# A change to a kernel

A Trainium2 kernel in raw Bass. Each change is traced through the code before it is run; then its result is given, and at the end why.

## The inputs

From the reference program:

~~~python
D_MODEL = 1024
BATCH = 1
SEQ = 512
DEPTH = 2
CTX_LEN = 256
GRID_W = 64
N_EVEN = (DEPTH + 1) // 2
N_ODD = DEPTH // 2
N_MOD = 9
D_FF = 2816
NORM_EPS = 1e-6
NEG_INF = -1e30
ROPE_BASE = 10000.0
NA_HEADS = 8
NA_HD = 64
NA_WIN_H = 8
NA_WIN_W = 16
NA_QB_W = 16
NA_KB_W = NA_QB_W + NA_WIN_W
NA_PROJ = 3 * NA_HEADS * NA_HD
DN_HEADS = 4
DN_DK = 128
DN_DV = 128
DN_CONV = 5
DN_CHUNK = 64
DN_QKV = DN_HEADS * (2 * DN_DK + DN_DV)
DN_PROJ = DN_QKV + DN_HEADS * DN_DV + 4 * DN_HEADS
EVEN_PROJ = NA_PROJ + DN_PROJ
EVEN_MIX_W = NA_HEADS * NA_HD + DN_HEADS * DN_DV
SWA_HEADS = 16
SWA_KV_HEADS = 4
SWA_HD = 64
SWA_WINDOW = 128
SWA_BLOCK = 128
ODD_PROJ = (SWA_HEADS + 2 * SWA_KV_HEADS) * SWA_HD
ODD_MIX_W = SWA_HEADS * SWA_HD
kernel_name = "hybrid_na_deltanet_swa_prefix_dit"
_drawn_inputs = setup_inputs
def setup_inputs(seed: int = 0) -> dict:
    key = jax.random.key(seed)
    ks = jax.random.split(key, 20)
    f32 = jnp.float32
    def nrm(k, shape, fan_in, gain=1.0):
        return jax.random.normal(k, shape, f32) * (gain * fan_in ** -0.5)
    dt = jnp.exp(jax.random.uniform(ks[14], (N_EVEN, 2, DN_HEADS), f32, math.log(1e-3), math.log(1e-1)))
    return {
        "x": jax.random.normal(ks[0], (BATCH, SEQ, D_MODEL), f32),
        "c": jax.random.normal(ks[1], (BATCH, D_MODEL), f32),
        "ctx": jax.random.normal(ks[2], (BATCH, CTX_LEN, D_MODEL), f32),
        "c_ctx": jax.random.normal(ks[3], (D_MODEL,), f32),
        "ada_w": nrm(ks[4], (DEPTH, D_MODEL, N_MOD * D_MODEL), D_MODEL, 0.5),
        "ada_b": 0.02 * jax.random.normal(ks[5], (DEPTH, N_MOD * D_MODEL), f32),
        "norm_g": 1.0 + 0.02 * jax.random.normal(ks[6], (DEPTH, 3, D_MODEL), f32),
        "ffn_w_up": nrm(ks[7], (DEPTH, 2, D_MODEL, 2 * D_FF), D_MODEL),
        "ffn_w_down": nrm(ks[8], (DEPTH, 2, D_FF, D_MODEL), D_FF),
        "even_w_in": nrm(ks[9], (N_EVEN, D_MODEL, EVEN_PROJ), D_MODEL),
        "even_w_out": nrm(ks[10], (N_EVEN, EVEN_MIX_W, D_MODEL), EVEN_MIX_W),
        "na_rpb": 0.1 * jax.random.normal(ks[11], (N_EVEN, NA_HEADS, 2 * NA_WIN_H - 1, 2 * NA_WIN_W - 1), f32),
        "dn_conv_w": nrm(ks[12], (N_EVEN, DN_CONV, DN_QKV), DN_CONV),
        "dn_a_log": jnp.log(jax.random.uniform(ks[13], (N_EVEN, 2, DN_HEADS), f32, 1.0, 16.0)),
        "dn_dt_bias": dt + jnp.log(-jnp.expm1(-dt)),
        "dn_norm_w": 1.0 + 0.02 * jax.random.normal(ks[15], (N_EVEN, DN_DV), f32),
        "odd_w_in": nrm(ks[16], (N_ODD, D_MODEL, ODD_PROJ), D_MODEL),
        "odd_w_out": nrm(ks[17], (N_ODD, ODD_MIX_W, D_MODEL), ODD_MIX_W),
        "swa_sink": jax.random.normal(ks[18], (N_ODD, SWA_HEADS), f32),
        "final_norm_g": 1.0 + 0.02 * jax.random.normal(ks[19], (D_MODEL,), f32),
    }
def setup_inputs(seed=0):
    import zlib
    import numpy as np
    out = dict(_drawn_inputs(seed))
    spreads = {}
    factors = {'norm_g': 7.243,
     'na_rpb': 23.609,
     'dn_norm_w': 8.0,
     'swa_sink': 8.0,
     'final_norm_g': 8.127}
    for name, (base, spread) in spreads.items():
        noise = np.random.default_rng([zlib.crc32(name.encode()), seed]).standard_normal(out[name].shape)
        drawn = base * np.exp(spread * noise) if base else spread * noise
        out[name] = __import__('jax').numpy.asarray(drawn.astype(out[name].dtype))
    for name, factor in factors.items():
        out[name] = (out[name] * factor).astype(out[name].dtype)
    return out
~~~

## The kernel

This version passes the check below. Parts that the changes do not touch are left out, as marked.

~~~python
import numpy as np
import concourse.bass as bass
from concourse import mybir
from contextlib import ExitStack
D = 1024
T_LAT, T_CTX = 512, 256
T = T_LAT + T_CTX
P = 128
KD = D // P
DEPTH = 2
N_MOD = 9
D_FF = 2816
FFC = D_FF // P
PARTS = [8, 7, 7]
EPS = 1e-6
LAT, CTX = (0, T_LAT), (T_LAT, T)
NA_HEADS, DN_HEADS, SWA_HEADS, SWA_KV = 8, 4, 16, 4
HD = 64
GRID_W, ROWS = 64, T_LAT // 64
NA_PROJ = 3 * NA_HEADS * HD
DN_QKV = DN_HEADS * 3 * P
CONV = 5
RAW_SLOTS, SPLIT_SLOTS = 4, 3
ADA_SPLIT = 4
ADA_FIRST = 7
NEG = -1e30
def segments(layer, f):
    return [LAT] if (layer, f) == (DEPTH - 1, 1) else [LAT, CTX]
def ffn_products(layer, f):
    items = []
    j = 0
    for part, n in enumerate(PARTS):
        for c in range(n):
            items += [("gate", layer, f, part, c, j), ("up", layer, f, part, c, j)]
            j += 1
        items += [("down", layer, f, part, i) for i in range(KD)]
    return items
def insert_before(items, match, extra):
    at = next(i for i, x in enumerate(items) if x[:len(match)] == match)
    return items[:at] + extra + items[at:]
def ada_products(layer, terms):
    return [("ada", layer, t, q) for t in terms for q in range(ADA_SPLIT)]
def spread(items, extra, first=0, last=None):
    last = len(items) if last is None else last
    at = [first + (last - first) * (i + 1) // (len(extra) + 1) for i in range(len(extra))]
    out = []
    for i, x in enumerate(items + [None]):
        out += [e for e, a in zip(extra, at) if a == i]
        out += [x] if x is not None else []
    return out
# ... lines 51 to 64 left out
SCAN = [[4, 5, 0, 1, 2, 3], [5, 4, 3, 2, 1, 0]]
STEPS = T // P
LEVELS = 7
def attention_products(layer, units, values_before):
    items = [("S", u, a) for u in units[:2] for a in range(2)]
    for u in units:
        items += values_before.get(u, []) + [("PT", u)]
        items += [("S", u + 2, a) for a in range(2) if u + 2 <= units[-1]]
        items.append(("O", u))
        if last_of_block(u):
            items.append(("Y", block_of(u)))
    return items
def block_of(u):
    return u // 4 if u < 24 else 6 + (u - 24) // 8
def last_of_block(u):
    return u % 4 == 3 if u < 24 else (u - 24) % 8 == 7
def even_products():
    s = [("norm", 1)]
    s += [("proj", 0, w, i) for w in ("dq", "dk", "dv") for i in range(4)] + [("proj", 0, "ab", 0)]
    s += [("proj", 0, "z", i) for i in range(4)]
    norms = [("l2", w, i) for w in ("dq", "dk") for i in range(4)]
    for i, x in enumerate([("proj", 0, w, i) for w in ("nq", "nk", "nv") for i in range(4)]):
        s += [x] + norms[i:i + 1]
    s += [("cum",)]
    both = lambda kind, *r: [(kind, r[0], d, *r[1:]) for d in range(2)]
    def inverse(st):
        out = both("dnA", st) + both("dnT", st)
        for k in range(1, LEVELS):
            out += both("dnN", st, k) + both("dnY", st, k) + (both("dnX", st, k) if k < LEVELS - 1 else [])
        return out
    ada = ada_products(1, range(N_MOD))
    share = -(-len(ada) // STEPS)
    s += inverse(0)
    for st in range(STEPS):
        scan = both("dnV", st) + (both("dnK", st) if st else []) + both("dnU", st) + both("dnO", st)
        mine, ada = ada[:share], ada[share:]
        if st < STEPS - 1:
            s += spread(spread(inverse(st + 1), mine), scan)
        else:
            s += spread(scan, mine)
    s += [("dny", t) for t in range(STEPS)]
    before = {4 * jb: [("vt", 0, jb)] for jb in range(4)}
    before[0] = [("vt", 0, 4)] + before[0]
    s += attention_products(0, list(range(24)), before)
    return s + [("out", 0, i) for i in range(KD)]
def odd_products():
    s = [("norm", 4)]
    order = [("proj", 1, w, i) for w, n in (("k", 2), ("q", 8)) for i in range(n)]
    for i, x in enumerate(order):
        s.append(x)
        if i:
            s.append(("rope", i - 1))
        if i == 1:
            s += [("proj", 1, "v", 0), ("proj", 1, "v", 1)]
    s += [("rope", len(order) - 1), ("vt", 1, 0), ("vt", 1, 1)]
    s += attention_products(1, list(range(24, 56)), {})
    return s + [("out", 1, i) for i in range(KD)]
RESIDUAL = ("down", "out")
def weight_slots(items):
    out = []
    for x in items:
        if x[0] in ("gate", "up", "out", "proj"):
            out.append((x, KD, 16 if x[2] == "ab" else P))
        elif x[0] == "down":
            out.append((x, PARTS[x[3]], P))
    return out
def build(nc, a, out, items):
    f32, f32r = mybir.dt.float32, mybir.dt.float32r
    ALU, ACT = mybir.AluOpType, mybir.ActivationFunctionType
# ... lines 134 to 139 left out
    norm_no = {x: i for i, x in enumerate([x for x in items if x[0] == "norm"])}
# ... lines 141 to 156 left out
    final = norm_items[-1]
    with ExitStack() as ctx:
        def sb(name, shape, dt=f32):
            return ctx.enter_context(nc.sbuf_tensor(name, shape, dt))
        def sem(name):
            return ctx.enter_context(nc.semaphore(name))
# ... lines 163 to 171 left out
        mod = sb("mod", [P, DEPTH, N_MOD, KD, 2])
        mean_w = sb("mean_w", [P, P])
        ones_w = sb("ones_w", [P, P])
        ident = sb("ident", [P, P])
# ... lines 176 to 179 left out
        sq = [sb(f"sq{i}", [P, T]) for i in range(2)]
        sumsq = sb("sumsq", [P, T])
        std = sb("std", [P, T])
# ... lines 183 to 185 left out
        def region(name):
            guard = ExitStack()
            return guard, lambda n, shape, dt=f32: guard.enter_context(nc.sbuf_tensor(n, shape, dt))
        guard_u, ub = region("u")
        uh = ub("uh", [P, KD, T], f32r)
        ul = ub("ul", [P, KD, T], f32r)
# ... lines 192 to 206 left out
        ab, decay, beta, gc, eg, nbe, kdec, egl = (db(n, [P, STEPS, 16 if n == "ab" else 8])
                                               for n in ("ab", "g", "beta", "gc", "eg", "nbe", "kdec", "egl"))
# ... lines 209 to 234 left out
        dE, dEM, dEQ, dA, dAT, dQS = ([wb(f"{n}{i}", [P, 4, P]) for i in range(4)] for n in ("dE", "dEM", "dEQ", "dA", "dAT", "dQS"))
# ... lines 236 to 241 left out
        scratch = nc.dram_tensor("spill", (16, P, T), f32, kind="Internal").ap()
        toeplitz = nc.dram_tensor("toeplitz", (16, NA_HEADS, 15, 48), f32, kind="Internal").ap()
        bias_hbm = nc.dram_tensor("bias_hbm", (3, NA_HEADS, ROWS, 16, ROWS, 32), f32, kind="Internal").ap()
        psum = ctx.enter_context(nc.psum_tensor("psum", [P, 4096], f32))
        x_loaded, c_loaded, const_loaded = sem("x_loaded"), sem("c_loaded"), sem("const_loaded")
        raw_loaded = [sem(f"raw_loaded{i}") for i in range(RAW_SLOTS)]
        start_loaded = [sem(f"start_loaded{i}") for i in range(ADA_FIRST)]
        ada_loaded = sem("ada_loaded")
        hi_split, lo_split = sem("hi_split"), sem("lo_split")
        product_done = sem("product_done")
        sc_ready, eps_set = sem("sc_ready"), sem("eps_set")
        ada_evacuated, mod_ready = sem("ada_evacuated"), sem("mod_ready")
        squared, sq_summed, std_ready, rstd_ready = sem("squared"), sem("sq_summed"), sem("std_ready"), sem("rstd_ready")
        normed, u_hi, u_lo = sem("normed"), sem("u_hi"), sem("u_lo")
        silu_done, glu_done, a_hi, a_lo = sem("silu_done"), sem("glu_done"), sem("a_hi"), sem("a_lo")
        h_updated = sem("h_updated")
        (conv_centre, conv_tap, convolved, staged, l2_squared, l2_std, l2_inv, l2_done, ab_read, gate_chain, gates_ready,
         cum_read, cum_scaled) = (sem(n) for n in
            "conv_centre conv_tap convolved staged l2_squared l2_std l2_inv l2_done ab_read gate_chain gates_ready cum_read cum_scaled".split())
        (dif_done, decay_ready, em_ready, eq_ready, lmat_done, a_ready, at_ready, qk_ready, x1_ready, y1_ready, n_ready, y_ready,
         x_ready, vb_ready, kd_ready, r_ready, qs_ready, vn_ready, s_ready, o_part, o_ready) = (sem("dn_" + n) for n in
            "dif_done decay_ready em_ready eq_ready lmat_done a_ready at_ready qk_ready x1_ready y1_ready n_ready y_ready x_ready vb_ready kd_ready r_ready qs_ready vn_ready s_ready o_part o_ready".split())
        (o_squared, o_summed, o_std, o_inv, o_normed, z_loaded0, z_loaded1, dny_read, dny_hi, dny_lo) = (sem("dn_" + n) for n in
# ... lines 265 to 275 left out
        out_ready, out_stored = sem("out_ready"), [sem(f"out_stored{i}") for i in range(2)]
        def work(x):
            return 2 * (x[1] % 2) + x[2]
        def group(x):
            return 2 * x[1] + x[2]
        def released(x):
# ... lines 282 to 327 left out
        tenants, before = {}, {}
# ... lines 329 to 332 left out
        def banks_of(x):
            return psum[:, 512 * place[x][0]:512 * sum(place[x])]
        def segs_of(x):
            if x[0] in ("gate", "up", "down"):
                return segments(x[1], x[2])
            if x[0] == "norm":
                return [LAT] if x[1] >= 5 else [LAT, CTX]
            return [LAT] if x[:2] == ("out", 1) or x[:3] == ("proj", 1, "q") else [LAT, CTX]
        def x_before(*match):
            at = next(i for i, x in enumerate(items) if x[:len(match)] == match)
            return [y for y in items[:at] if y[0] in RESIDUAL][-1]
        CONSTS = 16 * 8
        def gate_term(x):
            return 5 if x[0] == "out" else 3 * (2 * x[2]) + 2
        def u_source(x):
            return norm_no[[y for y in norm_items if number[y] < number[x]][-1]]
# ... lines 349 to 370 left out
        def width(u):
            return P * len(attention(u, 0)[2])
        def prob(u, a_):
            return (prob_e if u < 24 else prob_o)[2 * (u % 2) + a_]
        def probT(u):
            return (probT_e if u < 24 else probT_o)[:, 0:2 * width(u) // P, :]
        def otok(b):
            return (otok_e if b < 6 else otok_o)[b % 2]
        def tile_of(u):
            return u % 4 if u < 24 else (u - 24) % KD
        def y_target(t, b):
            if b < 4:
                return t[:, 0:4, 0:T_LAT].rearrange("p k (r c) -> p k r c", c=GRID_W)[:, :, :, 16 * b:16 * b + 16]
            if b < 6:
                return t[:, 0:4, T_LAT + P * (b - 4):T_LAT + P * (b - 4) + P]
            return t[:, :, P * (b - 6):P * (b - 6) + P]
        def y_source(pair, b):
            if b < 4:
                return pair[:, 0:4 * P].rearrange("p (k r c) -> p k r c", k=4, c=16)
            return pair[:, 0:(4 if b < 6 else KD) * P].rearrange("p (k q) -> p k q", q=P)
        def per_head(t, tile, d):
            return t[:, tile, 4 * d:4 * d + 4].unsqueeze(2).to_broadcast([P, 4, P])
        def over_heads(m):
            return masks[:, m, :].unsqueeze(1).to_broadcast([P, 4, P])
        v_cols = lambda f: sq[f // 2][:, 2 * P * (f % 2):2 * P * (f % 2) + 2 * P]
        l2_items = list(no.get("l2", {}))
        rope_items = [x for x in odd_no if x[2] in ("k", "q")]
        rope_no = rope_items.index
        o_part_no = {x: j for j, x in enumerate(
            [x for x in items if x[0] == "dnO" and not (SCAN[1 - x[2]].index(SCAN[x[2]][x[1]]) > x[1])])}
        y_tmp = lambda t: cacc[t % 2][:, 0:4 * P].rearrange("p (k q) -> p k q", q=P)
        def l2_after(x):
            if not l2_items:
                return None
            at = number[x]
            ahead = [j for j, y in enumerate(l2_items) if number[y] == at + 4]
            return ahead[0] if ahead else None
        U, STRICT, LEVEL = [0, 1], [2, 3], [4, 4 + LEVELS]
        def pair4(pair, half):
            return pair[:, 512 * half:512 * half + 512].rearrange("p (h s) -> p h s", s=P)
        block = ctx.enter_context(nc.Block())
        @block.sync
        def _(sp):
# ... lines 414 to 418 left out
            sp.dma_start(ones_w[:, :], a["ones_w"]).then_inc(const_loaded, 16)
            sp.dma_start(ident[:, :], a["ident"]).then_inc(const_loaded, 16)
            sp.dma_start(rows[:, :], a["rows"].to_broadcast([P, 40])).then_inc(const_loaded, 16)
            sp.dma_start(conv_w[:, :, :], a["conv_w"]).then_inc(const_loaded, 16)
            sp.dma_start(dn_w[:, :], a["dn_w"]).then_inc(const_loaded, 16)
            nada = 0
            windows = [(o, r, hd) for o in range(3) for r in range(ROWS) for hd in range(NA_HEADS)]
            def table(c):
                sp.dma_start(toeplitz[c], a["rpb"][:, :, 15 - c:63 - c]).then_inc(table_made, 16)
            def window(o, r, hd):
                sp.dma_start(bias_hbm[o, hd, r], toeplitz[:, hd, ROWS - 1 - r:2 * ROWS - 1 - r, 16 - 8 * o:48 - 8 * o]) \
                    .then_inc(bias_made, 16)
            def load_bias(u):
                jb, i = divmod(u, 4)
                sp.dma_start(bias[u % 2][:, :, :], bias_hbm[[0, 1, 1, 2][jb], 2 * i:2 * i + 2]
                             .rearrange("h r c a k -> (r c) h (a k)")).then_inc(bias_loaded[u % 2], 16)
            for x in items:
# ... lines 436 to 459 left out
                if x == ("proj", 0, "dq", 0):
                    sp.wait_ge(h_updated, KD * len(PARTS))
                    sp.dma_start(masks[:, :, :], a["masks"]).then_inc(masks_loaded, 16)
                if x[0] == "dny":
# ... lines 464 to 472 left out
                if x[0] == "vt" and x == ("vt", 0, 4):
                    sp.wait_ge(dny_lo, STEPS)
                    for w in range(3):
                        sp.dma_start(nqkv[:, w, :, :], scratch[4 + 4 * w:8 + 4 * w].rearrange("k p t -> p k t")) \
# ... lines 477 to 484 left out
                if x == ("proj", 1, "k", 0):
                    sp.wait_ge(h_updated, res_no[x_before("proj", 1)] + 1)
                    for dst, src in ((rope_c, "rope_c"), (rope_s, "rope_s"), (rope_p, "rope_p"), (wmask, "wmask")):
                        sp.dma_start(dst[(slice(None),) * len(dst.shape)], a[src]).then_inc(rope_loaded, 16)
            for i in range(KD):
                sp.wait_ge(out_ready, i + 1)
                sp.dma_start(out[i], sq[i % 2][:, 0:T_LAT]).then_inc(out_stored[i % 2], 16)
            for i in range(2):
                sp.wait_ge(out_stored[i], 16 * KD // 2)
        @block.gpsimd
        def _(pool):
            nc.gpsimd.memset(eps[:, :], EPS).then_inc(eps_set, 1)
            done = [0]
            def split_up_to(n_slots):
                while done[0] < min(n_slots, len(slots)):
                    n = done[0]
                    _, k, w = slots[n]
                    pool.wait_ge(hi_split, n + 1)
                    nc.gpsimd.tensor_tensor(wl[n % SPLIT_SLOTS][:, 0:k * w], raw[n % RAW_SLOTS][:, 0:k * w],
                                            wh[n % SPLIT_SLOTS][:, 0:k * w].bitcast(f32), ALU.subtract).then_inc(lo_split, 1)
                    done[0] += 1
            for x in items:
                split_up_to(sum(number[y] <= number[x] + 2 for y, _, _ in slots))
                if x[0] == "dnA":
                    d, n, b = x[2], group(x), work(x)
                    pool.wait_ge(decay_ready, n + 1)
                    if n == 0:
                        pool.wait_ge(masks_loaded, 16)
                    nc.gpsimd.tensor_tensor(dEM[b][:, :, :], dE[b][:, :, :], over_heads(STRICT[d]), ALU.mult).then_inc(em_ready, 1)
                    nc.gpsimd.tensor_tensor(dEQ[b][:, :, :], dE[b][:, :, :], over_heads(U[d]), ALU.mult).then_inc(eq_ready, 1)
                elif x[0] == "dnT":
                    d, n, b = x[2], group(x), work(x)
                    pool.wait_ge(a_ready, n + 1)
                    nc.gpsimd.tensor_tensor(dX[b][:, :, :], dA[b][:, :, :], over_heads(LEVEL[d]), ALU.mult).then_inc(x1_ready, 1)
                    pool.wait_ge(at_ready, n + 1)
                    pool.wait_ge(eq_ready, n + 1)
                    nc.gpsimd.tensor_tensor(dY[b][:, :, :], dAT[b][:, :, :], over_heads(LEVEL[1 - d]), ALU.mult).then_inc(y1_ready, 1)
                elif x == ("dny", 0):
                    for t in range(STEPS):
                        if t < 2:
                            pool.wait_ge(o_ready, 2 * STEPS)
                            pool.wait_ge(spilled_by[t], 16 * 8)
                        if t >= 2:
                            pool.wait_ge(o_summed, t - 1)
                        nc.gpsimd.tensor_tensor(cacc[t % 2][:, 0:4 * P], o_acc[:, t, :], o_acc[:, t, :], ALU.mult).then_inc(o_squared, 1)
                elif x[0] == "vt" and x[1] == 0 and x[2] < 4:
                    jb = x[2]
                    pool.wait_ge(na_loaded, 48)
                    pool.wait_ge(product_done, number[("vt", 0, jb - 1 if jb else 4)] + 1)
                    c0 = [0, 8, 24, 32][jb]
                    for f in range(4):
# ... lines 536 to 538 left out
                elif x[0] == "S" and x[1] < 16 and x[2] == 0:
                    u = x[1]
                    pool.wait_ge(bias_loaded[u % 2], 16 * (u // 2 + 1))
                    if u == 0:
                        pool.wait_ge(m8_loaded, 16)
                    b = bias[u % 2][:, :, :]
                    nc.gpsimd.tensor_scalar(b, b, float(HD) ** 0.5, None, ALU.mult).then_inc(bias_scaled, 1)
                    pool.wait_ge(bias_scaled, u + 1)
                    nc.gpsimd.tensor_tensor(b, b, m8[:, [0, 1, 1, 2][u // 4], :].unsqueeze(1).to_broadcast([P, 2, 2 * P]),
                                            ALU.add).then_inc(bias_ready, 1)
        @block.scalar
        def _(act):
            done = [0]
            def split_up_to(n_slots):
                while done[0] < min(n_slots, len(slots)):
                    n = done[0]
                    _, k, w = slots[n]
                    act.wait_ge(raw_loaded[n % RAW_SLOTS], 16 * (n // RAW_SLOTS + 1))
                    if n >= SPLIT_SLOTS:
                        act.wait_ge(product_done, number[slots[n - SPLIT_SLOTS][0]] + 1)
                    nc.scalar.activation(wh[n % SPLIT_SLOTS][:, 0:k * w], raw[n % RAW_SLOTS][:, 0:k * w],
                                         ACT.Copy).then_inc(hi_split, 1)
                    done[0] += 1
            def square(m, i):
                k = KD * m + i
                if k >= 2:
                    act.wait_ge(sq_summed, k - 1)
                nc.scalar.activation(sq[i % 2][:, :], h[:, i, :], ACT.Square).then_inc(squared, 1)
            act.wait_ge(c_loaded, 16)
            nc.scalar.activation(ada_tmp[:, :, :], sc[:, :, :], ACT.Sigmoid).then_inc(sc_ready, 1)
# ... lines 569 to 572 left out
            for x in items:
                i = number[x]
                split_up_to(sum(number[y] <= i + 2 for y, _, _ in slots))
                if x[0] == "norm":
# ... lines 577 to 579 left out
                    if m:
                        act.wait_ge(rstd_ready, m)
                    nc.scalar.activation(std[:, 0:last], banks_of(x)[:, 0:last], ACT.Sqrt,
                                         bias=eps[:, :]).then_inc(std_ready, 1)
                    if x != final:
                        layer, s = x[1] // 3, x[1] % 3
                        for k in range(KD):
                            act.wait_ge(normed, KD * m + k + 1)
                            for v, (lo, hi) in enumerate(segs_of(x)):
                                ins = nc.scalar.activation(uh[:, k, lo:hi], sq[k % 2][:, lo:hi], ACT.Identity,
                                                           bias=mod[:, layer, 3 * s, k, v:v + 1])
                            ins.then_inc(u_hi, 1)
                elif x[0] == "gate":
                    g = glu_no[x[1:]]
                    last = segs_of(x)[-1][1]
                    act.wait_ge(product_done, i + 1)
                    if g >= 2:
                        act.wait_ge(glu_done, g - 1)
                    nc.scalar.activation(sg[g % 2][:, 0:last], banks_of(x)[:, 0:last], ACT.Silu).then_inc(silu_done, 1)
# ... lines 599 to 632 left out
                elif x[0] == "l2":
                    j = no["l2"][x]
                    act.wait_ge(product_done, i + 1)
                    if j:
                        act.wait_ge(l2_inv, j)
                    nc.scalar.activation(std[:, :], banks_of(x)[:, 0:T], ACT.Sqrt, bias=eps[:, :]).then_inc(l2_std, 1)
                elif x[0] == "cum":
                    act.wait_ge(ab_read, 1)
# ... lines 641 to 645 left out
                    nc.scalar.activation(ea[:, :], rows[:, 0:8], ACT.Exp).then_inc(gate_chain, 1)
                    nc.scalar.activation(beta[:, :, :], ab[:, :, 8:16], ACT.Sigmoid).then_inc(gate_chain, 1)
                    act.wait_ge(product_done, i + 1)
                    nc.scalar.activation(eg[:, :, :], banks_of(x)[:, 0:48].rearrange("p (t c) -> p t c", c=8), ACT.Exp)
# ... lines 650 to 675 left out
                elif x[0] == "dny":
                    t = x[1]
                    if t == 0:
                        act.wait_ge(o_summed, STEPS)
                        nc.scalar.activation(oss[:, :, :], oss[:, :, :], ACT.Sqrt, bias=eps[:, :], scale=1.0 / P).then_inc(o_std, 1)
                    act.wait_ge(dny_read, t + 1)
                    nc.scalar.activation(uh[:, 4:8, P * t:P * t + P], y_tmp(t), ACT.Copy).then_inc(dny_hi, 1)
                elif x[0] == "vt":
                    act.wait_ge(product_done, i + 1)
# ... lines 685 to 728 left out
                if x[0] in ("proj", "l2") and l2_after(x) is not None:
                    j = l2_after(x)
                    act.wait_ge(convolved, 12)
                    if j >= 2:
                        act.wait_ge(product_done, number[l2_items[j - 2]] + 1)
                    nc.scalar.activation(sq[j % 2][:, :], dqkv[:, j // 4, j % 4, :], ACT.Square).then_inc(l2_squared, 1)
                if x in squares:
                    act.wait_ge(h_updated, res_no[x] + 1)
                    square(*squares[x])
        @block.vector
        def _(dve):
            dve.wait_ge(sc_ready, 1)
            nc.vector.tensor_tensor(sc[:, :, :], sc[:, :, :], ada_tmp[:, :, :], ALU.mult).then_inc(sc_ready, 1)
            dve.wait_ge(const_loaded, CONSTS)
            def add_square(m, i):
                k = KD * m + i
                dve.wait_ge(squared, k + 1)
                if i == 0:
                    nc.vector.tensor_copy(sumsq[:, :], sq[0][:, :]).then_inc(sq_summed, 1)
                else:
                    dve.wait_ge(sq_summed, k)
                    nc.vector.tensor_tensor(sumsq[:, :], sumsq[:, :], sq[i % 2][:, :], ALU.add).then_inc(sq_summed, 1)
            def low_part(m, k, x):
                layer, s = x[1] // 3, x[1] % 3
                dve.wait_ge(u_hi, KD * m + k + 1)
                for v, (lo, hi) in enumerate(segs_of(x)):
                    ins = nc.vector.scalar_tensor_tensor(out=ul[:, k, lo:hi], in0=sq[k % 2][:, lo:hi],
                                                         scalar=mod[:, layer, 3 * s, k, v:v + 1],
                                                         in1=uh[:, k, lo:hi].bitcast(f32), op0=ALU.add, op1=ALU.subtract)
                ins.then_inc(u_lo, 1)
            for i in range(KD):
                add_square(0, i)
            for x in items:
                i = number[x]
                if x[0] == "ada":
                    n, t, two = ada_no[x], x[2], slice(2 * x[3], 2 * x[3] + 2)
                    spread_out = lambda v: v.unsqueeze(2).to_broadcast([P, 2, 2])
                    tmp = ada_tmp[:, 0:2, :]
                    dve.wait_ge(product_done, i + 1)
                    if n:
                        dve.wait_ge(mod_ready, n)
                    nc.vector.tensor_tensor(tmp, banks_of(x)[:, 0:4].rearrange("p (k v) -> p k v", v=2),
                                            spread_out(ada_b[:, x[1], t, two]), ALU.add).then_inc(ada_evacuated, 1)
                    dve.wait_ge(ada_evacuated, n + 1)
                    dst = mod[:, x[1], t, two, :]
                    if t % 3 == 0:
                        nc.vector.tensor_copy(dst, tmp).then_inc(mod_ready, 1)
                    elif t % 3 == 1:
                        nc.vector.scalar_tensor_tensor(out=dst, in0=tmp, scalar=1.0, in1=spread_out(norm_g[:, 3 * x[1] + t // 3, two]),
                                                       op0=ALU.add, op1=ALU.mult).then_inc(mod_ready, 1)
                    else:
                        nc.vector.tensor_scalar(dst, tmp, 1.0 if t == 5 else 0.5, None, ALU.mult).then_inc(mod_ready, 1)
                elif x[0] == "norm":
# ... lines 782 to 784 left out
                    dve.wait_ge(std_ready, m + 1)
                    nc.vector.reciprocal(rstd[:, 0:last], std[:, 0:last]).then_inc(rstd_ready, 1)
                    dve.wait_ge(rstd_ready, m + 1)
                    if x != final:
                        dve.wait_ge(mod_ready, max(ada_no[("ada", layer, 3 * s + t, ADA_SPLIT - 1)] for t in range(2)) + 1)
                    for k in range(KD):
                        if x == final:
                            if k >= 2:
                                dve.wait_ge(out_stored[k % 2], 16 * (k // 2))
                            nc.vector.scalar_tensor_tensor(out=sq[k % 2][:, 0:last], in0=h[:, k, 0:last],
                                                           scalar=norm_g[:, 3 * DEPTH, k:k + 1], in1=rstd[:, 0:last],
                                                           op0=ALU.mult, op1=ALU.mult).then_inc(out_ready, 1)
                            continue
                        if k >= 2:
                            dve.wait_ge(u_lo, KD * m + k - 1)
                        for v, (lo, hi) in enumerate(segs_of(x)):
                            ins = nc.vector.scalar_tensor_tensor(out=sq[k % 2][:, lo:hi], in0=h[:, k, lo:hi],
                                                                 scalar=mod[:, layer, 3 * s + 1, k, v:v + 1],
                                                                 in1=rstd[:, lo:hi], op0=ALU.mult, op1=ALU.mult)
                        ins.then_inc(normed, 1)
                        if k:
                            low_part(m, k - 1, x)
                    if x != final:
                        low_part(m, KD - 1, x)
                elif x[0] == "up":
                    g, c = glu_no[x[1:]], x[4]
                    last = segs_of(x)[-1][1]
                    dve.wait_ge(product_done, i + 1)
                    dve.wait_ge(silu_done, g + 1)
                    if g >= 2:
                        dve.wait_ge(a_lo, g - 1)
                    nc.vector.tensor_tensor(af[g % 2][:, 0:last], sg[g % 2][:, 0:last], banks_of(x)[:, 0:last],
                                            ALU.mult).then_inc(glu_done, 1)
                    dve.wait_ge(a_hi, g + 1)
                    nc.vector.tensor_tensor(al[:, c, 0:last], af[g % 2][:, 0:last], ah[:, c, 0:last].bitcast(f32),
                                            ALU.subtract).then_inc(a_lo, 1)
                elif x in conv_no:
                    c = conv_no[x]
# ... lines 823 to 833 left out
                elif x[0] == "proj" and x[2] == "ab":
                    dve.wait_ge(product_done, i + 1)
                    nc.vector.tensor_tensor(ab[:, :, :], banks_of(x)[:, 0:96].rearrange("p (t c) -> p t c", c=16),
                                            rows[:, 8:24].unsqueeze(1).to_broadcast([P, STEPS, 16]), ALU.add).then_inc(ab_read, 1)
                elif x[0] == "l2":
                    j = no["l2"][x]
                    dve.wait_ge(l2_std, j + 1)
                    if j:
                        dve.wait_ge(l2_done, j)
                    nc.vector.reciprocal(rstd[:, :], std[:, :]).then_inc(l2_inv, 1)
                    dve.wait_ge(l2_inv, j + 1)
                    qk = dqkv[:, j // 4, j % 4, :]
                    nc.vector.scalar_tensor_tensor(out=qk, in0=rstd[:, :], scalar=float(P) ** -0.5 if j < 4 else 1.0, in1=qk,
                                                   op0=ALU.mult, op1=ALU.mult).then_inc(l2_done, 1)
                elif x[0] == "cum":
                    dve.wait_ge(gate_chain, 5)
                    nc.vector.scalar_tensor_tensor(out=decay[:, :, :], in0=ab[:, :, 0:8], scalar=0.0, in1=sp_a[:, :, :],
                                                   op0=ALU.max, op1=ALU.add).then_inc(gate_chain, 1)
                    dve.wait_ge(gate_chain, 6)
                    nc.vector.scalar_tensor_tensor(out=decay[:, :, :], in0=decay[:, :, :], scalar=-1.0,
# ... lines 854 to 858 left out
                    dve.wait_ge(cum_scaled, 1)
                    nc.vector.tensor_tensor(kdec[:, :, :], cols(48), gc[:, :, :], ALU.subtract).then_inc(cum_scaled, 1)
                    nc.vector.scalar_tensor_tensor(out=nbe[:, :, :], in0=beta[:, :, :], scalar=-1.0, in1=eg[:, :, :],
                                                   op0=ALU.mult, op1=ALU.mult).then_inc(cum_read, 1)
                elif x[0] == "dnA":
                    d, n, tile, b = x[2], group(x), SCAN[x[2]][x[1]], work(x)
                    dve.wait_ge(product_done, i + 1)
                    nc.vector.tensor_tensor(dE[b][:, :, :], pair4(banks_of(x), 0), per_head(gc, tile, d),
                                            ALU.subtract).then_inc(dif_done, 1)
                    dve.wait_ge(em_ready, n + 1)
                    for hd in range(4):
                        ins = nc.vector.scalar_tensor_tensor(out=dA[b][:, hd, :], in0=pair4(banks_of(x), 1)[:, hd, :],
                                                             scalar=beta[:, tile, 4 * d + hd:4 * d + hd + 1],
                                                             in1=dEM[b][:, hd, :], op0=ALU.mult, op1=ALU.mult)
                    ins.then_inc(lmat_done, 1)
                    dve.wait_ge(lmat_done, n + 1)
                    nc.vector.tensor_tensor(dA[b][:, :, :], dA[b][:, :, :], ident[:, :].unsqueeze(1).to_broadcast([P, 4, P]),
                                            ALU.add).then_inc(a_ready, 1)
                elif x[0] == "dnT":
                    d, n, b = x[2], group(x), work(x)
                    dve.wait_ge(product_done, i + 1)
                    dve.wait_ge(eq_ready, n + 1)
                    nc.vector.tensor_tensor(dQK[b][:, :, :], pair4(banks_of(x), 1), dEQ[b][:, :, :], ALU.mult).then_inc(qk_ready, 1)
                elif x[0] == "dnN":
                    d, k, b = x[2], x[3], work(x)
                    dve.wait_ge(product_done, i + 1)
                    nc.vector.tensor_tensor(dN[b][:, :, :], pair4(banks_of(x), 0), over_heads(LEVEL[d] + k), ALU.mult).then_inc(n_ready, 1)
                elif x[0] == "dnX":
                    dve.wait_ge(product_done, i + 1)
                    nc.vector.tensor_copy(dX[work(x)][:, :, :], pair4(banks_of(x), 0)).then_inc(x_ready, 1)
                elif x[0] == "dnV":
                    d, tile, b = x[2], SCAN[x[2]][x[1]], work(x)
                    dve.wait_ge(product_done, i + 1)
                    nc.vector.tensor_tensor(dVb[b][:, :, :], pair4(banks_of(x), 0), per_head(beta, tile, d), ALU.mult).then_inc(vb_ready, 1)
                    dve.wait_ge(cum_scaled, 3)
                    nc.vector.tensor_tensor(dKd[b][:, :, :], pair4(banks_of(x), 1), per_head(kdec, tile, d), ALU.mult).then_inc(kd_ready, 1)
                elif x[0] == "dnK":
                    d, tile, n, b = x[2], SCAN[x[2]][x[1]], group(x), work(x)
# ... lines 897 to 904 left out
                elif x[0] == "dnO":
# ... lines 906 to 922 left out
                    if first:
                        nc.vector.tensor_tensor(oa, pair4(pair, 0), dQS[b][:, :, :], ALU.add).then_inc(o_ready, 1)
                    else:
                        dve.wait_ge(o_ready, n)
                        nc.vector.tensor_tensor(oa, oa, dQS[b][:, :, :], ALU.add).then_inc(o_part, 1)
                        dve.wait_ge(o_part, o_part_no[x] + 1)
                        nc.vector.tensor_tensor(oa, pair4(pair, 0), oa, ALU.add).then_inc(o_ready, 1)
                elif x[0] == "dny":
                    t = x[1]
# ... lines 932 to 1014 left out
                elif x[0] in RESIDUAL:
                    k = x[-1]
                    dve.wait_ge(product_done, i + 1)
                    dve.wait_ge(mod_ready, ada_no[("ada", x[1], gate_term(x), ADA_SPLIT - 1)] + 1)
                    if res_no[x] >= KD:
                        dve.wait_ge(h_updated, res_no[x] - KD + 1)
# ... lines 1021 to 1032 left out
        def _(pe):
            def dense(x, pair, xh, xl, ready=None):
                n = slot_of[x]
                _, K, w = slots[n]
# ... lines 1037 to 1048 left out
            for x in items:
# ... lines 1050 to 1063 left out
                elif x[0] == "norm":
                    pe.wait_ge(sq_summed, KD * (norm_no[x] + 1))
                    pe.wait_ge(const_loaded, CONSTS)
                    for lo, hi in segs_of(x):
# ... lines 1068 to 1074 left out
                            for ut, wt, first, last in ((uh, wh, k == 0, False), (uh, wl, False, False), (ul, wh, False, k == KD - 1)):
                                ins = nc.tensor.matmul(pair[:, 16 * t:16 * t + 16], ut[:, k, P * t:P * t + P],
                                                       wt[n % SPLIT_SLOTS][:, 16 * k:16 * k + 16], start=first, stop=last)
                    ins.then_inc(product_done, 1)
                elif x in slot_of:
                    m = u_source(x)
                    ready = None
                    if x[0] in ("gate", "up", "proj") and fresh_norm[0] != m:
                        fresh_norm[0] = m
                        ready = lambda k: pe.wait_ge(u_lo, KD * m + k + 1)
                    if x[0] == "down" and x[4] == 0:
                        first = glu_no[next(y for y in items if y[0] == "up" and y[1:4] == x[1:4])[1:]]
                        ready = lambda k: pe.wait_ge(a_lo, first + k + 1)
                    if x[0] == "out" and x[2] == 0:
                        pe.wait_ge(y_lo, 6 if x[1] == 0 else 10)
                        pe.wait_ge(dny_lo, STEPS)
                    src = (ah, al) if x[0] == "down" else (uh, ul)
                    dense(x, pair, *src, ready=ready).then_inc(product_done, 1)
                elif x[0] == "l2":
                    j = no["l2"][x]
# ... lines 1095 to 1120 left out
                elif x[0] == "dnT":
                    d, tile, b = x[2], SCAN[x[2]][x[1]], work(x)
                    for hd in range(4):
                        nc.tensor.matmul(pair4(pair, 1)[:, hd, :], dqkv[:, 1, hd, P * tile:P * tile + P],
                                         dqkv[:, 0, hd, P * tile:P * tile + P], start=True, stop=True)
                    pe.wait_ge(a_ready, group(x) + 1)
                    for hd in range(4):
                        ins = nc.tensor.transpose(pair4(pair, 0)[:, hd, :], dA[b][:, hd, :], ident[:, :])
                    ins.then_inc(product_done, 1)
                elif x[0] == "dnN":
# ... lines 1131 to 1134 left out
                    else:
                        pe.wait_ge(x_ready, no["dnX"][("dnX", x[1], d, k - 1)] + 1)
                    for hd in range(4):
                        ins = nc.tensor.matmul(pair4(pair, 0)[:, hd, :], dAT[b][:, hd, :], dX[b][:, hd, :], start=True, stop=True)
                    ins.then_inc(product_done, 1)
                elif x[0] == "dnY":
                    d, k, n, b = x[2], x[3], group(x), work(x)
                    pe.wait_ge(n_ready, no["dnN"][("dnN",) + x[1:]] + 1)
                    if k == 1:
                        pe.wait_ge(y1_ready, n + 1)
# ... lines 1145 to 1147 left out
                elif x[0] == "dnX":
                    b = work(x)
                    pe.wait_ge(y_ready, no["dnY"][("dnY",) + x[1:]] + 1)
                    for hd in range(4):
                        ins = nc.tensor.transpose(pair4(pair, 0)[:, hd, :], dY[b][:, hd, :], ident[:, :])
# ... lines 1153 to 1259 left out
def feature_major(v):
    return v.reshape(-1, P, v.shape[-1]).transpose(1, 0, 2)
def weight_of(x, n, inputs):
    if x[0] in ("gate", "up"):
        w = inputs["ffn_w_up"][x[1], x[2]]
        c = x[5] * P + (D_FF if x[0] == "up" else 0)
        return w[:, c:c + P]
    if x[0] == "down":
        r = sum(PARTS[:x[3]]) * P
        return inputs["ffn_w_down"][x[1], x[2]][r:r + PARTS[x[3]] * P, x[4] * P:(x[4] + 1) * P]
    return mixer_weight(x, inputs)
def query_heads(t):
    per = SWA_HEADS // SWA_KV
    return [(2 * (t // per) + a) * per + t % per for a in range(2)]
# ... lines 1274 to 1290 left out
def constants():
# ... lines 1292 to 1297 left out
    for jb in (0, 1, 3):
# ... lines 1299 to 1302 left out
        m8.append(np.tile(np.where(ok, 0.0, NEG * HD ** 0.5), (ROWS, ROWS)))
# ... lines 1304 to 1319 left out
    ada = inputs["ada_w"].reshape(DEPTH, KD, P, N_MOD, ADA_SPLIT, 2, P).transpose(0, 3, 4, 2, 5, 1, 6)
# ... lines 1321 to 1336 left out
def kernel(**inputs):
# ... lines 1338 to 1343 left out
    aps = {k: nc.dram_tensor(f"in_{k}", v.shape, mybir.dt.from_np(v.dtype), kind="ExternalInput").ap()
           for k, v in arrays.items()}
    out = nc.dram_tensor("out_h", (KD, P, T_LAT), mybir.dt.float32, kind="ExternalOutput").ap()
# ... lines 1347 to 1350 left out
~~~

## The check

Each version is built for the chip and then run in the instruction-level simulator with its race detector on. The run must end, and the outputs must be finite and agree with the reference within bounds. A version can fail by a data race, a semaphore race, a deadlock, NaN or inf, wrong values, a read of memory that it has not written, or a refusal by the build. The simulator fills memory that was never written with NaN and refuses most reads of bytes that still belong to an earlier tile.

## Change 1, to the kernel above

~~~diff
--- before.py
+++ after.py
@@ -87,21 +87,35 @@
         s += [x] + norms[i:i + 1]
     s += [("cum",)]
     both = lambda kind, *r: [(kind, r[0], d, *r[1:]) for d in range(2)]
-    def inverse(st):
-        out = both("dnA", st) + both("dnT", st)
+    def step(st, scan, mine):
+        gaps = [both("dnT", st)]
         for k in range(1, LEVELS):
-            out += both("dnN", st, k) + both("dnY", st, k) + (both("dnX", st, k) if k < LEVELS - 1 else [])
+            gaps += [both("dnN", st, k), both("dnY", st, k)] + ([both("dnX", st, k)] if k < LEVELS - 1 else [])
+        out = both("dnA", st) + mine[:1] + scan[:2]
+        scan, mine = scan[2:], mine[1:]
+        n = len(gaps)
+        for i, g in enumerate(gaps):
+            out += g
+            out += scan[len(scan) * i // 9:len(scan) * (i + 1) // 9] if i < 9 else []
+            out += mine[len(mine) * i // n:len(mine) * (i + 1) // n]
+        return out
+    def merge(scan, mine):
+        out = []
+        for i in range(max(len(scan), len(mine))):
+            out += scan[i:i + 1] + mine[i:i + 1]
         return out
     ada = ada_products(1, range(N_MOD))
-    share = -(-len(ada) // STEPS)
-    s += inverse(0)
+    s += step(0, [], ada[:6])
+    ada = ada[6:]
     for st in range(STEPS):
-        scan = both("dnV", st) + (both("dnK", st) if st else []) + both("dnU", st) + both("dnO", st)
+        s += both("dnV", st)
+        scan = (both("dnK", st) if st else []) + both("dnU", st) + both("dnO", st)
+        share = -(-len(ada) // (STEPS - st))
         mine, ada = ada[:share], ada[share:]
         if st < STEPS - 1:
-            s += spread(spread(inverse(st + 1), mine), scan)
+            s += step(st + 1, scan, mine)
         else:
-            s += spread(scan, mine)
+            s += merge(scan, mine)
     s += [("dny", t) for t in range(STEPS)]
     before = {4 * jb: [("vt", 0, jb)] for jb in range(4)}
     before[0] = [("vt", 0, 4)] + before[0]
@@ -252,7 +266,7 @@
         sc_ready, eps_set = sem("sc_ready"), sem("eps_set")
         ada_evacuated, mod_ready = sem("ada_evacuated"), sem("mod_ready")
         squared, sq_summed, std_ready, rstd_ready = sem("squared"), sem("sq_summed"), sem("std_ready"), sem("rstd_ready")
-        normed, u_hi, u_lo = sem("normed"), sem("u_hi"), sem("u_lo")
+        normed, u_hi, u_lo = sem("normed"), sem("u_hi"), [sem(f"u_lo{i}") for i in range(2)]
         silu_done, glu_done, a_hi, a_lo = sem("silu_done"), sem("glu_done"), sem("a_hi"), sem("a_lo")
         h_updated = sem("h_updated")
         (conv_centre, conv_tap, convolved, staged, l2_squared, l2_std, l2_inv, l2_done, ab_read, gate_chain, gates_ready,
@@ -399,6 +413,16 @@
         o_part_no = {x: j for j, x in enumerate(
             [x for x in items if x[0] == "dnO" and not (SCAN[1 - x[2]].index(SCAN[x[2]][x[1]]) > x[1])])}
         y_tmp = lambda t: cacc[t % 2][:, 0:4 * P].rearrange("p (k q) -> p k q", q=P)
+        def normed_tile(k):
+            return sq[0] if k % 2 == 0 else (sq[1], std)[k // 2 % 2]
+        def low_part(engine, wait_ge, x, k):
+            m, layer, s = norm_no[x], x[1] // 3, x[1] % 3
+            wait_ge(u_hi, KD * m + k + 1)
+            for v, (lo, hi) in enumerate(segs_of(x)):
+                ins = engine.scalar_tensor_tensor(out=ul[:, k, lo:hi], in0=normed_tile(k)[:, lo:hi],
+                                                  scalar=mod[:, layer, 3 * s, k, v:v + 1],
+                                                  in1=uh[:, k, lo:hi].bitcast(f32), op0=ALU.add, op1=ALU.subtract)
+            ins.then_inc(u_lo[k % 2], 1)
         def l2_after(x):
             if not l2_items:
                 return None
@@ -505,7 +529,10 @@
                     done[0] += 1
             for x in items:
                 split_up_to(sum(number[y] <= number[x] + 2 for y, _, _ in slots))
-                if x[0] == "dnA":
+                if x[0] == "norm" and x != final:
+                    for k in range(1, KD, 2):
+                        low_part(nc.gpsimd, pool.wait_ge, x, k)
+                elif x[0] == "dnA":
                     d, n, b = x[2], group(x), work(x)
                     pool.wait_ge(decay_ready, n + 1)
                     if n == 0:
@@ -586,7 +613,7 @@
                         for k in range(KD):
                             act.wait_ge(normed, KD * m + k + 1)
                             for v, (lo, hi) in enumerate(segs_of(x)):
-                                ins = nc.scalar.activation(uh[:, k, lo:hi], sq[k % 2][:, lo:hi], ACT.Identity,
+                                ins = nc.scalar.activation(uh[:, k, lo:hi], normed_tile(k)[:, lo:hi], ACT.Identity,
                                                            bias=mod[:, layer, 3 * s, k, v:v + 1])
                             ins.then_inc(u_hi, 1)
                 elif x[0] == "gate":
@@ -748,14 +775,17 @@
                 else:
                     dve.wait_ge(sq_summed, k)
                     nc.vector.tensor_tensor(sumsq[:, :], sumsq[:, :], sq[i % 2][:, :], ALU.add).then_inc(sq_summed, 1)
-            def low_part(m, k, x):
-                layer, s = x[1] // 3, x[1] % 3
-                dve.wait_ge(u_hi, KD * m + k + 1)
-                for v, (lo, hi) in enumerate(segs_of(x)):
-                    ins = nc.vector.scalar_tensor_tensor(out=ul[:, k, lo:hi], in0=sq[k % 2][:, lo:hi],
-                                                         scalar=mod[:, layer, 3 * s, k, v:v + 1],
-                                                         in1=uh[:, k, lo:hi].bitcast(f32), op0=ALU.add, op1=ALU.subtract)
-                ins.then_inc(u_lo, 1)
+            def a_matrix(x):
+                d, n, tile, b = x[2], group(x), SCAN[x[2]][x[1]], work(x)
+                dve.wait_ge(em_ready, n + 1)
+                for hd in range(4):
+                    ins = nc.vector.scalar_tensor_tensor(out=dA[b][:, hd, :], in0=pair4(banks_of(x), 1)[:, hd, :],
+                                                         scalar=beta[:, tile, 4 * d + hd:4 * d + hd + 1],
+                                                         in1=dEM[b][:, hd, :], op0=ALU.mult, op1=ALU.mult)
+                ins.then_inc(lmat_done, 1)
+                dve.wait_ge(lmat_done, n + 1)
+                nc.vector.tensor_tensor(dA[b][:, :, :], dA[b][:, :, :], ident[:, :].unsqueeze(1).to_broadcast([P, 4, P]),
+                                        ALU.add).then_inc(a_ready, 1)
             for i in range(KD):
                 add_square(0, i)
             for x in items:
@@ -795,17 +825,17 @@
                                                            scalar=norm_g[:, 3 * DEPTH, k:k + 1], in1=rstd[:, 0:last],
                                                            op0=ALU.mult, op1=ALU.mult).then_inc(out_ready, 1)
                             continue
-                        if k >= 2:
-                            dve.wait_ge(u_lo, KD * m + k - 1)
+                        if k >= 2 and k % 2 == 0:
+                            dve.wait_ge(u_lo[0], KD // 2 * m + k // 2)
+                        elif k >= 4:
+                            dve.wait_ge(u_lo[1], KD // 2 * m + k // 2 - 1)
                         for v, (lo, hi) in enumerate(segs_of(x)):
-                            ins = nc.vector.scalar_tensor_tensor(out=sq[k % 2][:, lo:hi], in0=h[:, k, lo:hi],
+                            ins = nc.vector.scalar_tensor_tensor(out=normed_tile(k)[:, lo:hi], in0=h[:, k, lo:hi],
                                                                  scalar=mod[:, layer, 3 * s + 1, k, v:v + 1],
                                                                  in1=rstd[:, lo:hi], op0=ALU.mult, op1=ALU.mult)
                         ins.then_inc(normed, 1)
-                        if k:
-                            low_part(m, k - 1, x)
-                    if x != final:
-                        low_part(m, KD - 1, x)
+                        if k % 2:
+                            low_part(nc.vector, dve.wait_ge, x, k - 1)
                 elif x[0] == "up":
                     g, c = glu_no[x[1:]], x[4]
                     last = segs_of(x)[-1][1]
@@ -865,15 +895,9 @@
                     dve.wait_ge(product_done, i + 1)
                     nc.vector.tensor_tensor(dE[b][:, :, :], pair4(banks_of(x), 0), per_head(gc, tile, d),
                                             ALU.subtract).then_inc(dif_done, 1)
-                    dve.wait_ge(em_ready, n + 1)
-                    for hd in range(4):
-                        ins = nc.vector.scalar_tensor_tensor(out=dA[b][:, hd, :], in0=pair4(banks_of(x), 1)[:, hd, :],
-                                                             scalar=beta[:, tile, 4 * d + hd:4 * d + hd + 1],
-                                                             in1=dEM[b][:, hd, :], op0=ALU.mult, op1=ALU.mult)
-                    ins.then_inc(lmat_done, 1)
-                    dve.wait_ge(lmat_done, n + 1)
-                    nc.vector.tensor_tensor(dA[b][:, :, :], dA[b][:, :, :], ident[:, :].unsqueeze(1).to_broadcast([P, 4, P]),
-                                            ALU.add).then_inc(a_ready, 1)
+                    if d == 1:
+                        for y in range(2):
+                            a_matrix(("dnA", x[1], y))
                 elif x[0] == "dnT":
                     d, n, b = x[2], group(x), work(x)
                     dve.wait_ge(product_done, i + 1)
@@ -1081,7 +1105,7 @@
                     ready = None
                     if x[0] in ("gate", "up", "proj") and fresh_norm[0] != m:
                         fresh_norm[0] = m
-                        ready = lambda k: pe.wait_ge(u_lo, KD * m + k + 1)
+                        ready = lambda k: pe.wait_ge(u_lo[k % 2], KD // 2 * m + k // 2 + 1)
                     if x[0] == "down" and x[4] == 0:
                         first = glu_no[next(y for y in items if y[0] == "up" and y[1:4] == x[1:4])[1:]]
                         ready = lambda k: pe.wait_ge(a_lo, first + k + 1)
~~~

### Trace

1. The hunks in order.
 - Schedule: `inverse` becomes `step(st, scan, mine)`, `merge` is added, and dnV moves ahead of the next step.
 - `u_lo` becomes two semaphores.
 - `normed_tile` and a shared `low_part` are added, touching `sq[0]`, `sq[1]`, `std`, `ul`, `uh`, `mod`.
 - Pool takes odd `low_part`; ACT reads `normed_tile(k)`.
 - DVE: old `low_part` removed, `a_matrix` added; norm waits rewritten; dnA defers its second half to d == 1.
 - PE: `ready` waits on `u_lo[k % 2]`.

2. Does the schedule lose or duplicate an item? `gaps` holds dnT plus six dnN, six dnY and five dnX pairs, so n = 18. In `step(1, ...)` the scan has no dnK: dnU0 and dnU1 go out as `scan[:2]`, leaving two dnO. The slice `2*i//9` reaches 2 at i = 8. For st >= 1, dnK goes first and four remain; `4*9//9 = 4`. The `mine` slices run to i = 17, where `len*18//18` is complete. All are emitted once.

3. The ada count: 36 products, 6 in `step(0)`, leaving 30. The shares are ceil(30/6) = 5, ceil(25/5) = 5, down to ceil(5/1) = 5. All 36 are used, in increasing order. The last step merges six scan items with five ada items, and `max` covers both lists.

4. Do recurrence dependencies hold in the new order? dnV(st) follows all of step(st). dnK, dnU and dnO of st lie inside step(st+1), still in that order and d = 0 before d = 1. The buffers use `2 * (x[1] % 2) + x[2]`, so st and st+1 have different ones. Scan(st) ends before step(st+2) starts in the list. `o_part_no` is recomputed from `items`, and `group` counters still rise 0, 1, 2 in issue order.

5. dnA on DVE. For st = 0, d = 0 it writes `dE[0]` and increments `dif_done`; for d = 1 it writes `dE[1]`, then runs `a_matrix` for n = 0 and n = 1. These wait `em_ready` 1 and 2, and `lmat_done` 1 and 2; `a_ready` rises 1, 2. For st = 5 the values are 11 and 12. `both("dnA", st)` is adjacent, so nothing intervenes.

6. Could that deferral deadlock? `a_matrix` 0 now comes after the product of dnA d = 1. PE needs free banks for that product, and Pool's `em_ready` needs `decay_ready`, which follows `dif_done`. The Pool branch for dnA waits on no `a_ready`. PE meets `a_ready` only at dnT, after both dnA products in its queue. A circle would require dnA d = 1 to take dnA d = 0's banks. PSUM has eight banks and each pair takes two, so two pairs fit; the placement (`schedule`, `released`) is left out, and nothing printed makes the circle.

7. Can PE overwrite the d = 0 banks before the late read by `a_matrix`? The pair's second half is read before `lmat_done` and `a_ready`; the old code had the same read after `dif_done`. A release by either later semaphore still covers it. The `released` lines are left out. The d = 1 difference and the d = 0 A product are both on DVE, so they add no engine to a bank.

8. Work buffers: can `dE[b]` be rewritten at st+2 before Pool is done with it? DVE waited `em_ready` in `a_matrix` and `eq_ready` in dnT of step st, earlier in its queue. `dEM[b]` is rewritten after the new `dif_done` and `decay_ready`, which follow the old `a_matrix` and its `lmat_done` wait. Both close.

9. `normed_tile`: k = 0, 2, 4, 6 use `sq[0]`; k = 1, 5 use `sq[1]`; k = 3, 7 use `std`. For norm m, DVE writes k = 0, k = 1, runs low 0, then waits `u_lo[0] >= 4m + 1` before k = 2. Before k = 4 it is 4m + 2, before k = 6, 4m + 3. Each is exactly the previous even low part.

10. Odd tiles: k = 3 has no `u_lo` wait. Is `std` free then? Its reader is the reciprocal, and `dve.wait_ge(rstd_ready, m + 1)` stands before the loop. k = 5 waits `u_lo[1] >= 4m + 1`, the end of low 1 on `sq[1]`; k = 7 waits 4m + 2, the end of low 3 on `std`. Each low part waited `u_hi`, so the ACT read of the tile is also over.

11. DVE no longer finishes after low 5 and low 7. Who next writes `sq[1]` and `std`? ACT squares wait `h_updated`, which follows `product_done` of a residual product. The first dense product after each norm runs `ready(k)`, with `u_lo[1] >= 4m + k//2 + 1`, up to 4m + 4 for k = 7. So every later `product_done` follows all Pool reads. The l2 square waits `convolved`; the l2 and norm Sqrt writes of `std` wait `product_done`. All follow the first dense product after the norm.

12. What orders Pool's reads and writes? `u_hi >= KD*m + k + 1` follows ACT, which waited `normed`, which follows DVE's wait on `mod_ready` for both t = 0 and t = 1; so `mod` shift, tile and `uh` are written. Old `ul` readers are PE matmuls before the norm's PE product; ACT's Sqrt waits on that product, then DVE and `u_hi` follow. `segs_of(x)` gives the same columns to writer and readers, including norm 5 with `[LAT]`, so no unwritten column of `std` is read.

13. Semaphore ownership: `u_lo[0]` is incremented only by DVE, `u_lo[1]` only by Pool, four per norm. The final norm makes none on either engine: Pool has `x != final` and DVE takes `continue`. m counts match on PE through `u_source`. Every printed use of `u_lo` is indexed.

14. Does Pool blocking in a norm starve weight splits? `split_up_to` runs first for items up to number + 2, and its `hi_split` comes from ACT before ACT's own norm work. Products before the norm were split at earlier items. Pool then needs `u_hi`, needing `normed`, whose `u_lo` waits concern earlier k only. For k = 1: `normed` 8m + 2 follows no Pool event of that norm. No circle.

15. Operand legality on Pool: `scalar_tensor_tensor` reads SBUF tiles and a [P, 1] fp32 scalar, writes `ul` as f32r in SBUF, and touches no PSUM, which the Trainium skill forbids to GpSimd. An f32r output from Pool already occurs for `wl`. The Trainium skill does not say whether this particular instruction runs on GpSimd; this remains a residual doubt. Sharing ports with DVE only blocks one of them for a while.

16. Names: `std`, `sq`, `norm_no`, `segs_of`, `u_hi` and `mod` exist in the enclosing scope. `ul`, `uh` and `sq` keep their sizes; no space is added.

17. Weighing: no ordering hole or circle appears in the printed lines. The riskiest new access is Pool's read of `std` for k = 7, beside a later ACT Sqrt; it is closed by `ready = lambda k: pe.wait_ge(u_lo[k % 2], KD // 2 * m + k // 2 + 1)`. The doubts are the unseen bank placement and the Pool instruction. The forecast is a pass.

Verdict before the run: it passes the check (chance of passing: 80 in 100).

### Result

The version was refused by the build.

~~~text
ValueError: I-1143: Engine Pool is invalid for TensorScalarPtr instruction. Must be DVE. A scalar_tensor_tensor runs only on the Vector engine (DVE), and the compiler refuses the program. Use nc.vector.scalar_tensor_tensor
  line 1371, in kernel: build(nc, aps, out, items)
  line 518, in build: @block.gpsimd
  line 534, in _: low_part(nc.gpsimd, pool.wait_ge, x, k)
  line 422, in low_part: ins = engine.scalar_tensor_tensor(out=ul[:, k, lo:hi], in0=normed_tile(k)[:, lo:hi],
~~~

## Trying a fix

The build refuses I-1143: Pool is invalid for TensorScalarPtr, the form that `scalar_tensor_tensor` takes, and only DVE may run it. The message's chain goes from the Pool block's `low_part(nc.gpsimd, pool.wait_ge, x, k)` to `ins = engine.scalar_tensor_tensor(` in the shared helper. The change set this off by passing `nc.gpsimd` where the old helper used only `nc.vector`; step 15 left this as a doubt. Pool must keep the odd tiles, so it needs the same `(tile + shift) - uh` from an operation it already runs, `tensor_tensor`. The sum must stay in f32, so it goes back into `normed_tile(k)`, which ACT has finished reading at `u_hi`. A wait must separate Pool's write of the sum from its own read. No other printed Pool line uses the refused operation.

~~~diff
--- before.py
+++ after.py
@@ -268,4 +268,5 @@
         squared, sq_summed, std_ready, rstd_ready = sem("squared"), sem("sq_summed"), sem("std_ready"), sem("rstd_ready")
         normed, u_hi, u_lo = sem("normed"), sem("u_hi"), [sem(f"u_lo{i}") for i in range(2)]
+        tile_shifted = sem("tile_shifted")
         silu_done, glu_done, a_hi, a_lo = sem("silu_done"), sem("glu_done"), sem("a_hi"), sem("a_lo")
         h_updated = sem("h_updated")
@@ -519,4 +520,5 @@
         def _(pool):
             nc.gpsimd.memset(eps[:, :], EPS).then_inc(eps_set, 1)
+            shifts = 0
             done = [0]
             def split_up_to(n_slots):
@@ -532,5 +534,13 @@
                 if x[0] == "norm" and x != final:
                     for k in range(1, KD, 2):
-                        low_part(nc.gpsimd, pool.wait_ge, x, k)
+                        pool.wait_ge(u_hi, KD * norm_no[x] + k + 1)
+                        tile, last = normed_tile(k), segs_of(x)[-1][1]
+                        for v, (lo, hi) in enumerate(segs_of(x)):
+                            shift = mod[:, x[1] // 3, 3 * (x[1] % 3), k, v:v + 1].to_broadcast([P, hi - lo])
+                            nc.gpsimd.tensor_tensor(tile[:, lo:hi], tile[:, lo:hi], shift, ALU.add).then_inc(tile_shifted, 1)
+                            shifts += 1
+                        pool.wait_ge(tile_shifted, shifts)
+                        nc.gpsimd.tensor_tensor(ul[:, k, 0:last], tile[:, 0:last], uh[:, k, 0:last].bitcast(f32),
+                                                ALU.subtract).then_inc(u_lo[1], 1)
                 elif x[0] == "dnA":
                     d, n, b = x[2], group(x), work(x)
~~~

Pool now issues only `tensor_tensor`, as it does for `wl`. The add starts after ACT's `u_hi`, `tile_shifted` orders add before subtract, and one `u_lo[1]` increment per odd tile keeps every existing count. The segments adjoin from column 0, so one subtraction covers them. Remaining risks are one more semaphore, the `[P, 1]` broadcast, and a fault in the unseen bank placement that the refused build hid. A pass is more likely than not. Chance of passing: 77 in 100.

The patched version passed the check.

The run confirms the Pool sequence against the check; the patched version was not run on a chip. It cures the fault and keeps DVE and Pool sharing the low parts, at the price of two or three instructions per odd tile in place of one or two, a semaphore and the normed tile's old value. "Pool must keep the odd tiles" is a choice: DVE could take them. "Pool now issues only `tensor_tensor`" holds for this branch alone. No run tested the `tile_shifted` wait alone.

## Why change 1 failed

The deciding rule is about the engine, not the data: a `scalar_tensor_tensor` is accepted on the Vector engine alone. Operands, semaphores and order play no part in the refusal. Before the change, `low_part` stood inside the vector block and named `nc.vector` in its call, so it could reach no other engine; the new `engine` parameter removed that protection.

On a chip. The build refuses this version, so no program exists and nothing reaches a chip.

The trace in hindsight. Step 15 raised the deciding question and left it open; the false step is the forecast in step 17, which predicted a pass over that doubt. The precedent that step 15 offered was that `wl` is already an f32r output from Pool. The declaration of `wl` is not printed, and the precedent could show only that `nc.gpsimd.tensor_tensor` may write f32r; the patched version relies on that for `ul`, whose f32r declaration is printed, and its run bears it out.

The printed kernel gave a hint: its Pool lines issue `memset`, `tensor_tensor` and `tensor_scalar` with immediates, and each printed `scalar_tensor_tensor` is `nc.vector`. That is no proof, but it marks the call as an instruction newly put on an engine, and so the riskiest item. Step 17 listed the Pool instruction among its doubts, but named as riskiest Pool's read of `std`, a matter of ordering.

The counts in steps 2, 3, 9, 10 and 13 hold on recount. Step 13's ownership of `u_lo[1]` by Pool, four increments per norm, holds in the patched version too.

To carry over. When a change moves an instruction to another engine, check that the engine accepts that instruction before checking its waits; `scalar_tensor_tensor` is refused on Pool, although `tensor_tensor` and `tensor_scalar` with immediates are issued there.
